# A change to a kernel

A Trainium2 kernel in raw Bass. Each change is traced through the code before it is run; then its result is given, and at the end why.

## The inputs

From the reference program:

~~~python
D_MODEL = 1024
BATCH = 1
SEQ = 256
DEPTH = 1
ATT_HEADS = 8
HEAD_DIM = 64
ATT_WIDTH = ATT_HEADS * HEAD_DIM
MOBA_BLOCK = 256
MOBA_TOPK = 3
MOBA_QCHUNK = 32
REL_BUCKETS = 32
REL_MAX_DIST = 128
SSM_WIDTH = D_MODEL // 2
SSM_GROUP = 16
SSM_GROUPS = SSM_WIDTH // SSM_GROUP
SSM_STATE = 64
DT_MIN = 1e-3
DT_MAX = 1e-1
N_BRANCH = 2
IN_WIDTH = 3 * ATT_WIDTH + SSM_WIDTH + N_BRANCH * D_MODEL
N_EXPERTS = 32
TOP_K = 4
D_FF = D_MODEL
SWIGLU_ALPHA = 1.702
SWIGLU_LIMIT = 7.0
MOE_BLOCK = 256
RMS_EPS = 1e-6
N_MOD = 6
kernel_name = "hybrid_s5_moba_moe_adaln_block"
_drawn_inputs = setup_inputs
def setup_inputs(seed: int = 0) -> dict:
    key = jax.random.key(seed)
    ks = iter(jax.random.split(key, 32))
    f32 = jnp.float32
    L, D, G, P, C = DEPTH, D_MODEL, SSM_GROUPS, SSM_STATE, SSM_GROUP
    def nrm(shape, scale):
        return jax.random.normal(next(ks), shape, f32) * scale
    return {
        "x": nrm((BATCH, SEQ, D), 1.0),
        "c": nrm((BATCH, D), 1.0),
        "rel_bias": nrm((REL_BUCKETS, ATT_HEADS), 0.5),
        "w_ada": nrm((L, D, N_MOD * D), 0.5 * D ** -0.5),
        "b_ada": nrm((L, N_MOD * D), 0.02),
        "g_pre_mix": 1.0 + nrm((L, D), 0.05),
        "g_post_mix": 1.0 + nrm((L, D), 0.05),
        "g_pre_ffn": 1.0 + nrm((L, D), 0.05),
        "g_post_ffn": 1.0 + nrm((L, D), 0.05),
        "w_in": nrm((L, D, IN_WIDTH), D ** -0.5),
        "ssm_a_re": -0.5 + nrm((L, G, P), 0.01),
        "ssm_a_im": math.pi * jnp.arange(P, dtype=f32)[None, None, :] + nrm((L, G, P), 0.01),
        "ssm_log_dt": jax.random.uniform(next(ks), (L, G), f32,
                                         minval=math.log(DT_MIN), maxval=math.log(DT_MAX)),
        "ssm_b_re": nrm((L, G, P, C), (2 * C) ** -0.5),
        "ssm_b_im": nrm((L, G, P, C), (2 * C) ** -0.5),
        "ssm_c_re": nrm((L, G, C, P), (2 * P) ** -0.5 * 4.0),
        "ssm_c_im": nrm((L, G, C, P), (2 * P) ** -0.5 * 4.0),
        "ssm_d": nrm((L, SSM_WIDTH), 1.0),
        "w_glu": nrm((L, SSM_WIDTH, 2 * SSM_WIDTH), SSM_WIDTH ** -0.5),
        "w_ssm_out": nrm((L, SSM_WIDTH, D), SSM_WIDTH ** -0.5),
        "w_att_out": nrm((L, ATT_WIDTH, D), ATT_WIDTH ** -0.5),
        "w_out": nrm((L, D, D), D ** -0.5),
        "w_router": nrm((L, D, N_EXPERTS), D ** -0.5),
        "b_router": nrm((L, N_EXPERTS), 0.01),
        "w_exp_in": nrm((L, N_EXPERTS, D, 2 * D_FF), D ** -0.5),
        "b_exp_in": nrm((L, N_EXPERTS, 2 * D_FF), 0.01),
        "w_exp_out": nrm((L, N_EXPERTS, D_FF, D), D_FF ** -0.5),
        "b_exp_out": nrm((L, N_EXPERTS, D), 0.01),
    }
def setup_inputs(seed=0):
    import zlib
    import numpy as np
    out = dict(_drawn_inputs(seed))
    spreads = {}
    factors = {'g_post_ffn': 4.236,
     'ssm_a_re': 6.972,
     'b_router': 4.014,
     'b_exp_in': 8.0,
     'b_exp_out': 8.0}
    for name, (base, spread) in spreads.items():
        noise = np.random.default_rng([zlib.crc32(name.encode()), seed]).standard_normal(out[name].shape)
        drawn = base * np.exp(spread * noise) if base else spread * noise
        out[name] = __import__('jax').numpy.asarray(drawn.astype(out[name].dtype))
    for name, factor in factors.items():
        out[name] = (out[name] * factor).astype(out[name].dtype)
    return out
~~~

## The kernel

This version passes the check below. Parts that the changes do not touch are left out, as marked.

~~~python
from contextlib import ExitStack
import math
import numpy as np
import concourse.bass as bass
from concourse import mybir
F32 = mybir.dt.float32
F32R = mybir.dt.float32r
I32 = mybir.dt.int32
U32 = mybir.dt.uint32
ALU = mybir.AluOpType
ACT = mybir.ActivationFunctionType
AX = mybir.AxisListType.X
P = 128
D = 1024
T = 256
# ... lines 16 to 19 left out
SW = D // 2
KS = SW // P
GROUPS, GC, GP = 32, 16, 64
ST = GROUPS * GP // P
BUCKETS, MAX_DIST = 32, 128
NE, TOPK, FF = 32, 4, 1024
CAP = {"F": 96, "B": P, "H": P // 2, "Q": P // 4}
UNIT = P // 2
LIMIT, ALPHA = 7.0, 1.702
EPS = 1e-6
MASKED = -1.0e30
NOWHERE = 1000.0
GELU_C = math.sqrt(2.0 / math.pi)
ROUND = 12582912.0
C_ID, C_ONE, C_TRI, C_IOTA = 0, P, 2 * P, 3 * P
C_EVEN = 4 * P
C_ODD = C_EVEN + 1
C_KEY = C_ODD + 1
C_KEYC = C_KEY + NE
C_E = C_KEYC + 1
C_RANK = C_E + 1
C_HALF = C_RANK + NE
C_DIAG = C_HALF + P
C_HOT = C_DIAG + NE
N_HOT = 2 * T - 1
C_N = C_HOT + N_HOT
MIX = ["sc1a", "sh1a", "u", "sc1b", "sh1b", "q", "gt1a", "k", "gt1b", "v", "sh2a", "sh2b", "sc2a", "sc2b",
       "ga0", "ga1", "gs0", "gs1", "gt2a", "glu", "gt2b", "ao", "so", "wo0", "wo1"]
ADA = ["sc1a", "sh1a", "sc1b", "sh1b", "gt1a", "gt1b", "sh2a", "sh2b", "sc2a", "sc2b", "gt2a", "gt2b"]
ADA_BANK = [6, 7, 6, 7, 6, 7, 0, 1, 2, 3, 0, 1]
COLUMNS = [n for n, name in enumerate(ADA) if name[:2] in ("sc", "sh")]
FIRST_ROW = ADA.index("gt1a")
ADA_ROW = {n: 2 * ["sh1", "sc1", "gt1", "sh2", "sc2", "gt2"].index(n[:3]) + (n[3] == "b") for n in ADA}
MIX_SLOTS = 4
PW = 4096
GATHERS = ["F", "QQHH", "HHH", "QBQ", "HHH", "QBQ", "HHH", "QBQ", "HHH", "QBQ", "HQQ"]
KIND = "".join(GATHERS)
FIRST_OF = [sum(map(len, GATHERS[:g])) for g in range(len(GATHERS) + 1)]
GROUP_OF = [g for g, kinds in enumerate(GATHERS) for _ in kinds]
assert len(KIND) == NE and KIND[0] == "F"
WIDTH = [sum(CAP[k] for k in kinds) for kinds in GATHERS]
COLUMN = [sum(CAP[KIND[q]] for q in range(FIRST_OF[GROUP_OF[p]], FIRST_OF[GROUP_OF[p] + 1])
              if "FBHQ".index(KIND[q]) < "FBHQ".index(KIND[p]) or (KIND[q] == KIND[p] and q < p)) for p in range(NE)]
XE_W = max(WIDTH)
BY_SIZE = [p for kind in "FBHQ" for p in range(NE) if KIND[p] == kind]
N_BIG, N_HALF = KIND.count("B"), KIND.count("H")
SLOTS = 15
SLOT_W = 2048
SLOT_AT = [8, 9, 10, 11, 2, 3, 4, 5, 6, 7, 0, 1, 12, 13, 14]
def parts(g):
    n = 4 if WIDTH[g] <= 128 else 2
    return [(g, k, n) for k in range(0, KD, n)]
ROUNDS = parts(0)
FIRST_ROUNDS = len(ROUNDS)
ROUNDS_AT = {p: [] for p in range(NE)}
# ... lines 75 to 81 stand in the diff
CHUNK = [sum(2 if q in "FB" else 1 for q in KIND[:p]) for p in range(NE + 1)]
LOADS = [(0, "in", k) for k in range(8)] + [(0, "out", k) for k in range(4)] + [(1, "in", k) for k in range(8)]
for p in range(2, NE):
    LOADS += [(p, "in", k) for k in range(8)] + [(p - 1, "out", k) for k in range(4)]
LOADS += [(NE - 1, "out", k) for k in range(4)]
LOAD = {what: n for n, what in enumerate(LOADS)}
PASSES = -(-(T - CAP["Q"]) // UNIT)
FILLS = []
for name in MIX[:MIX.index("glu")] + ["ao", "glu", "so"]:
    if name in ("glu", "ao"):
        FILLS += [(name, b, "act") for b in range(4)]
    elif name == "so":
        FILLS += [(name, b, "dve") for b in range(4)]
    elif name not in ADA and name[:2] != "wo":
        FILLS += [(name, b, "act") for b in range(2)]
FILLS += [(f"wo{n}", a, "dve") for a in range(TT) for n in range(2)]
FILL = {(name, b): f for f, (name, b, _) in enumerate(FILLS)}
def used_up(n):
    return 1 + max(f for f, (name, _, _) in enumerate(FILLS) if name == MIX[n])
def emptied(f):
    who = FILLS[f][2]
    return who, sum(x[2] == who for x in FILLS[:f + 1])
def constants():
    c = np.zeros((P, C_N), np.float32)
    c[:, C_ID:C_ID + P] = np.eye(P)
    c[:, C_ONE:C_ONE + P] = 1.0
    c[:, C_TRI:C_TRI + P] = np.triu(np.ones((P, P)), 1)
    c[:, C_IOTA:C_IOTA + P] = np.arange(P)[None, :]
    exact = BUCKETS // 2
    for j in range(N_HOT):
        dist = T - 1 - j
        if dist < 0:
            c[BUCKETS, C_HOT + j] = 1.0
            continue
        large = exact + int(np.float32(np.log(np.float32(max(dist, 1)) / np.float32(exact)))
                            / np.float32(math.log(MAX_DIST / exact)) * np.float32(BUCKETS - exact))
        c[dist if dist < exact else min(large, BUCKETS - 1), C_HOT + j] = 1.0
    even = (np.arange(P) // GC) % 2 == 0
    c[:, C_EVEN] = even
    c[:, C_ODD] = ~even
    e = np.arange(NE)
    key = np.where(e == 0, 65536.0, -e)
    c[:, C_KEY:C_KEY + NE] = key
    c[:, C_KEYC] = key[np.arange(P) % NE]
    c[:, C_E] = np.arange(P) % NE
    c[:, C_RANK + np.array(BY_SIZE)] = np.arange(NE)
    c[:, C_DIAG:C_DIAG + NE] = (np.arange(P)[:, None] % NE) == e[None, :]
    c[:, C_HALF:C_HALF + P] = (np.arange(P)[:, None] // 64) == (np.arange(P)[None, :] // 64)
    return c
class Steps:
    def __init__(self, eng, sem):
        self.eng, self.sem, self.n, self.at = eng, sem, 0, 0
    def do(self, ins):
        ins.then_inc(self.sem, 1)
        self.n += 1
    def settle(self):
        self.eng.wait_ge(self.sem, self.at + self.n)
def build(nc, x, c, rel_bias, w_ada, b_ada, g_pre_mix, g_post_mix, g_pre_ffn, g_post_ffn, w_in,
# ... lines 140 to 143 left out
    with ctx:
# ... lines 145 to 175 left out
        psum = ctx.enter_context(nc.psum_tensor("psum", [P, 8, 512], F32))
        bank = [psum[:, i, :] for i in range(8)]
        bu_re, bu_im = psum[:, 0:2, 0:T], psum[:, 0:2, T:2 * T]
        at = [0]
# ... lines 180 to 249 left out
        rgT = routing(T)[0:2 * NE, :]
# ... lines 251 to 264 left out
        b2all = b2_place[NE:2 * NE, :]
# ... lines 266 to 285 left out
        sums = little(2)
# ... lines 287 to 335 left out
        gathered, xe_in, pick_turned, pickT_ready = sem("gathered"), sem("xe_in"), sem("pick_turned"), sem("pickT_ready")
# ... lines 337 to 339 left out
        acc_ready = sem("acc_ready")
        x_pick, x_gathered, x_in_place, x_up, x_g, x_u, x_th, x_act, x_turned, x_aT, x_y, x_copied, x_done = (
            sem(f"x_{n}") for n in ("pick", "gathered", "in_place", "up", "g", "u", "th", "act", "turned", "aT", "y",
# ... lines 343 to 366 left out
        def acc(a, n):
            return bank[4 + n][:, a * 256:(a + 1) * 256]
# ... lines 369 to 411 left out
        def _(sp):
# ... lines 413 to 457 left out
            first = slice(0, 1)
            for n in range(4):
                load(n, first)
            for name, s in (("ao", 1), ("so", 2), ("wo0", 3), ("wo1", 0)):
# ... lines 462 to 464 left out
                load(n, first)
                load(n + 1, first)
# ... lines 467 to 488 left out
        def _(pool):
# ... lines 490 to 556 left out
            pool.dma_start(b2all, b_exp_out[0]).then_inc(moe_in, 16)
# ... lines 558 to 581 left out
        def _(pe):
# ... lines 583 to 595 left out
            def ada_parts(n):
# ... lines 597 to 607 left out
                for k in range(KD):
                    q = k % 4
                    mm = pe.matmul(o[32 * q:32 * q + 32, :], cond_b[:, k, :], w[:, k, :], start=k < 4, stop=n in COLUMNS and k >= 4,
                                   tile_position=(0, 32 * q), skip_group_check=True)
                for q in range(0 if n in COLUMNS else 4):
                    v = slice(P * q, P * q + P)
                    mm = pe.matmul(o[32 * q:32 * q + 32, v], ident[:, r:r + 32], b_rows[:, v], start=False, stop=True,
                                   tile_position=(0, 32 * q), skip_group_check=True)
# ... lines 616 to 671 left out
            for half in range(2):
# ... lines 673 to 680 left out
                for b in range(2):
                    out_u = free_bank(FILL[("u", b)])
                    for m in range(2):
                        for n, k in enumerate((4 * half, 4 * half + 2, 4 * half + 1, 4 * half + 3)):
# ... lines 685 to 687 left out
                            mm = pe.matmul(out_u[:, m * T:(m + 1) * T], wu[:, k, col:col + P], hT[:, k, :],
                                           start=half == 0 and m == 0 and n == 0, stop=half == 1 and n == 3,
                                           skip_group_check=True)
# ... lines 691 to 693 left out
            def inputs_to_states(n):
# ... lines 695 to 700 left out
                for r in range(2):
                    for m in range(2):
                        st = 2 * n + m
                        j, q = st // 4, st % 4
                        mm = pe.matmul(bank[m][:, r * T:(r + 1) * T], BT[32 * q:32 * q + 32, r, j, :],
                                       uT[32 * q:32 * q + 32, j, :], start=True, stop=True,
                                       tile_position=(32 * q, 0))
                mm.then_inc(bu_done, 1)
            def states_to_outputs(n):
# ... lines 710 to 715 left out
                for m in range(2):
# ... lines 717 to 719 left out
                    pe.matmul(o, CT[:, 0, j, 32 * q:32 * q + 32], xre[n % 2][:, m * T:(m + 1) * T],
                              start=True, stop=False, tile_position=(0, 32 * q))
                    mm = pe.matmul(o, CT[:, 1, j, 32 * q:32 * q + 32], xim[n % 2][:, m * T:(m + 1) * T],
                                   start=False, stop=True, tile_position=(0, 32 * q))
# ... lines 724 to 737 left out
            def scores(h):
# ... lines 739 to 744 left out
                for a in range(TT):
                    mm = pe.matmul(o[:, a * P:a * P + (a + 1) * P], qT[r:r + 64, h // 2, a * P:(a + 1) * P],
                                   kT[r:r + 64, h // 2, 0:(a + 1) * P], start=True, stop=True,
                                   tile_position=(r, 0))
# ... lines 749 to 758 left out
            def values(h):
# ... lines 760 to 766 left out
                pe.matmul(o, vv[:, 0, h * HD:(h + 1) * HD], pt_m[h % 2][:, 0:T], start=True, stop=False,
                          tile_position=(0, r))
                pe.matmul(o[:, P:T], vv[:, 1, h * HD:(h + 1) * HD], pt_m[h % 2][:, T:3 * P],
                          start=False, stop=True, tile_position=(0, r)).then_inc(pv_done, 1)
# ... lines 771 to 821 left out
            def logits(a):
                pe.wait_ge(router_ready, 1)
                for k in range(KD):
                    if k % 4 == 0:
                        pe.wait_ge(rT_ready, 2 * a + k // 4 + 1)
                    mm = pe.matmul(bank[a][:, 0:NE], rT[:, k, a * P:(a + 1) * P], wr_scaled[:, k, :],
                                   start=k == 0, stop=k == KD - 1)
                mm.then_inc(logit_done, 1)
            for name in ("wo0", "wo1"):
                tokens(name, 0, aoT)
            tokens("wo0", 1, aoT)
            pe.wait_ge(ada_emptied, len(ADA))
            turn_x1(0)
            logits(0)
            tokens("wo1", 1, aoT)
            pe.wait_ge(mask_ready, 1)
            pe.matmul(bank[3][:, 0:NE], tri, msk[:, 0, :], start=True, stop=True, skip_group_check=True)
            for v in (slice(NE, 2 * NE), slice(2 * NE, 3 * NE)):
                pe.matmul(bank[3][:, v], ones, msk[:, 0, :], start=False, stop=False, skip_group_check=True)
            turn_x1(1)
            logits(1)
            pe.wait_ge(mask_ready, 2)
            pe.matmul(bank[3][:, NE:2 * NE], tri, msk[:, 1, :], start=False, stop=True, skip_group_check=True)
            pe.matmul(bank[3][:, 2 * NE:3 * NE], ones, msk[:, 1, :], start=False, stop=True, skip_group_check=True
                      ).then_inc(rank_done, 1)
            def gather(n, out_b):
                g, k0, k_n = ROUNDS[n]
                pe.wait_ge(pick_ready, g + 1)
                pe.wait_ge(normed, 2 * TT)
                w = WIDTH[g]
                for j in range(k_n):
                    k = k0 + j
                    for a in range(TT):
                        mm = pe.matmul(out_b[:, j * w:(j + 1) * w], h2[:, a, k * P:(k + 1) * P], pick[:, g % 2, a, 0:w],
                                       start=a == 0, stop=a == TT - 1)
                mm.then_inc(gathered, 1)
            pe.wait_ge(moe_in, 80)
            for n in range(FIRST_ROUNDS):
                gather(n, bank[4 + n])
                if n == 0:
                    pe.wait_ge(rg_ready, 1)
                    for a in range(TT):
                        mm = pe.transpose(bank[2][0:2 * NE, a * P:(a + 1) * P], rg[:, a, :], ident)
                    mm.then_inc(rg_turned, 1)
            pe.wait_ge(pos_ready, 1)
            pe.matmul(bank[1][0:1, 2 * NE:3 * NE], cst[0:NE, C_E:C_E + 1], pos[0:NE, :], start=True, stop=True
                      ).then_inc(order_done, 1)
            pe.wait_ge(rgT_ready, 1)
            pe.wait_ge(order_ready, 1)
            for a in range(TT):
                pe.matmul(bank[0][:, a * NE:(a + 1) * NE], rgT[0:NE, a * P:(a + 1) * P], pos[0:NE, :],
                          start=True, stop=True)
            for a in range(TT):
                mm = pe.matmul(bank[1][:, a * NE:(a + 1) * NE], rgT[NE:2 * NE, a * P:(a + 1) * P], pos[NE:2 * NE, :],
                               start=True, stop=True)
# ... lines 877 to 883 stand in the diff
                                  start=a == 0, stop=False, skip_group_check=True)
            left = [None]
            def shared_bank(copied, count):
                if left[0]:
                    pe.wait_ge(*left[0])
                left[0] = (copied, count)
                return bank[3]
            def arrived(p, which, k):
                n = LOAD[(p, which, k)]
                pe.wait_ge(w_in_sem[n % SLOTS], 16 * (n // SLOTS + 1))
                return slot_w(n % SLOTS), w_free[n % SLOTS]
            def up(p, h):
                c = CHUNK[p] + h
                if c:
                    pe.wait_ge(u_ready, c)
                if p > 1:
                    pe.wait_ge(y_copied, p - 1)
                g = GROUP_OF[p]
                pe.wait_ge(xe_in, THROUGH[g])
                rows = xe[:, g % 2, :, COLUMN[p]:COLUMN[p] + CAP[KIND[p]]]
                for k in range(8):
                    w, free = arrived(p, "in", k)
                    for b in range(2):
                        if is_big(p):
                            mm = pe.matmul(bank[b], rows[:, k, :], w[:, FF * b + 512 * h:FF * b + 512 * h + 512],
                                           start=k == 0, stop=False, skip_group_check=True)
                        elif KIND[p] == "H":
                            for n in range(2):
                                mm = pe.matmul(bank[b][64 * n:64 * n + 64, :], rows[:, k, :],
                                               w[:, FF * b + 512 * n:FF * b + 512 * n + 512], start=k == 0, stop=False,
                                               tile_position=(0, 64 * n), skip_group_check=True)
                        else:
                            for n in range(4):
                                mm = pe.matmul(bank[0][32 * n:32 * n + 32, 256 * b:256 * b + 256], rows[:, k, :],
                                               w[:, FF * b + 256 * n:FF * b + 256 * n + 256], start=k == 0 and b == 0, stop=False,
                                               tile_position=(0, 32 * n), skip_group_check=True)
                    if h == 1 or not is_big(p):
                        mm.then_inc(free, 1)
                pe.wait_ge(sel_ready, p + 1)
                for b in range(2):
                    if KIND[p] == "Q":
                        for i in range(2):
                            mm = pe.matmul(bank[0][:, 256 * b:256 * b + 256], sel[:, p % 2, i * P:(i + 1) * P],
                                           b1_hl[:, 512 * b + 256 * i:512 * b + 256 * i + 256], start=False, stop=i == 1,
                                           skip_group_check=True)
                    else:
                        half = slice(64 * h, 64 * h + 64) if is_big(p) else slice(0, P)
                        mm = pe.matmul(bank[b], sel[half, p % 2, 0:P], b1_hl[half, 512 * b:512 * b + 512],
                                       start=False, stop=True, skip_group_check=True)
                mm.then_inc(up_done, 1)
            def up_first():
                pe.wait_ge(order_ready, 2)
                pe.wait_ge(pos_ready, 1)
                for k in range(8):
                    pe.wait_ge(xe_in, 1 + k // ROUNDS[0][2])
                    w, free = arrived(0, "in", k)
                    for b in range(2):
                        for n in range(2):
                            pe.matmul(bank[b][64 * n:64 * n + 64, :], xe[:, 0, k, 0:64],
                                      w[:, FF * b + 512 * n:FF * b + 512 * n + 512], start=k == 0, stop=False,
                                      tile_position=(0, 64 * n), skip_group_check=True)
                    for b in range(2):
                        for n in range(4):
                            mm = pe.matmul(bank[2][32 * n:32 * n + 32, 256 * b:256 * b + 256], xe[:, 0, k, 64:96],
                                           w[:, FF * b + 256 * n:FF * b + 256 * n + 256], start=k == 0 and b == 0, stop=False,
                                           tile_position=(0, 32 * n), skip_group_check=True)
                    mm.then_inc(free, 1)
                pe.wait_ge(sel_ready, 1)
                for b in range(2):
                    mm = pe.matmul(bank[b], sel[:, 0, 0:P], b1_hl[:, 512 * b:512 * b + 512], start=False, stop=True,
                                   skip_group_check=True)
                mm.then_inc(up_done, 1)
                for b in range(2):
                    for i in range(2):
                        mm = pe.matmul(bank[2][:, 256 * b:256 * b + 256], sel[:, 1, i * P:(i + 1) * P],
                                       b1_hl[:, 512 * b + 256 * i:512 * b + 256 * i + 256], start=False, stop=i == 1,
                                       skip_group_check=True)
                mm.then_inc(up_done, 1)
            def down_first(s):
                w, free = arrived(0, "out", s)
                for j in range(2):
                    first, last = s == 0 and j == 0, s == 3 and j == 1
                    for n in range(2):
                        pe.matmul(bank[2][64 * n:64 * n + 64, :], aT[:, 0, 2 * (s % 2) + j, 64 * (s // 2):64 * (s // 2) + 64],
                                  w[:, D * j + 512 * n:D * j + 512 * n + 512], start=first, stop=last,
                                  tile_position=(0, 64 * n), skip_group_check=True)
                    for n in range(4):
                        mm = pe.matmul(bank[3][32 * n:32 * n + 32, 0:256], aT[:, 1, j, 32 * s:32 * s + 32],
                                       w[:, D * j + 256 * n:D * j + 256 * n + 256], start=first, stop=last,
                                       tile_position=(0, 32 * n), skip_group_check=True)
                mm.then_inc(y_ready if s == 3 else free, 1)
            def turn_act(p, h):
                c = CHUNK[p] + h
                if KIND[p] == "F":
                    out_b = bank[h]
                else:
                    out_b = shared_bank(aT_ready, c + 1)
                pe.wait_ge(act_ready, c + 1)
                for s in range(act_width(p, h) // 256):
                    for j in range(2):
                        q = 2 * s + j
                        mm = pe.transpose(out_b[:, q * P:(q + 1) * P], act_t[:, c % 2, 256 * s + j:256 * s + 256:2], ident)
                mm.then_inc(act_turned, 1)
            def down(p, s):
                c = CHUNK[p] + (s // 2 if is_big(p) else 0)
                if s == 0:
                    if p:
                        pe.wait_ge(y_copied, p)
                    if is_big(p):
                        pe.wait_ge(u_ready, CHUNK[p + 1] + 1)
                if s % 2 == 0:
                    pe.wait_ge(aT_ready, c + 1)
                w, free = arrived(p, "out", s)
                for j in range(2):
                    first, last = s == 0 and j == 0, s == 3 and j == 1
                    if KIND[p] == "Q":
                        for n in range(4):
                            mm = pe.matmul(bank[2][32 * n:32 * n + 32, 0:256], aT[:, c % 4, j, 32 * s:32 * s + 32],
                                           w[:, D * j + 256 * n:D * j + 256 * n + 256], start=first, stop=last,
                                           tile_position=(0, 32 * n), skip_group_check=True)
                        continue
                    lhs = aT[:, c % 4, 2 * (s % 2) + j, :]
                    for n in range(2):
                        rhs = w[:, D * j + 512 * n:D * j + 512 * n + 512]
                        if is_big(p):
                            mm = pe.matmul(bank[(2, 0)[n]], lhs, rhs, start=first, stop=last, skip_group_check=True)
                        else:
                            mm = pe.matmul(bank[2][64 * n:64 * n + 64, :], lhs[:, 64 * (s // 2):64 * (s // 2) + 64], rhs,
                                           start=first, stop=last, tile_position=(0, 64 * n), skip_group_check=True)
                if s == 3:
                    mm.then_inc(y_ready, 1)
                else:
                    mm.then_inc(free, 1)
            def turn_pick(p, h=0):
                n = PICKS[p] + h
                out_b = shared_bank(pickT_ready, n + 1)
                pe.wait_ge(pick_g_ready, n + 1)
                for a in range(TT):
                    mm = pe.transpose(out_b[:, a * P:(a + 1) * P], pick_g[:, a, :], ident)
                mm.then_inc(pick_turned, 1)
# ... lines 1024 to 1029 stand in the diff
                        turned = pickT_of(p, h)[:, a * P:(a + 1) * P]
                        for n in range(4):
                            m = 2 * (n % 2) + n // 2 if kind == "H" else n
                            rows = {"B": slice(0, P), "H": slice(64 * (m // 2), 64 * (m // 2) + 64),
                                    "Q": slice(32 * m, 32 * m + 32)}[kind]
                            col = 0 if kind == "Q" else 256 * (m % 2)
                            y = y_out[rows, (c + (m // 2 if kind == "B" else 0)) % 4, col:col + 256]
# ... lines 1037 to 1044 stand in the diff
            pe.wait_ge(b1_ready, 2)
            up_first()
            for r in range(len(ROUNDS_AT[0])):
                gather(next(gathers), bank[4 + r])
            turn_pick(0, 0)
            pe.wait_ge(u_ready, 1)
            turn_act(0, 0)
            turn_act(0, 1)
            pe.wait_ge(u_ready, 2)
            pe.wait_ge(pickT_ready, 1)
            pe.wait_ge(aT_ready, 2)
            for s in range(4):
                down_first(s)
            left[0] = (y_copied, 1)
            for p in range(1, NE):
# ... lines 1060 to 1067 stand in the diff
                    if p > 1:
                        down(p - 1, s)
                    if s < len(ROUNDS_AT[p]):
                        n = next(gathers)
# ... lines 1072 to 1081 stand in the diff
            pe.wait_ge(route_ready, 1)
            more = pe.value_load(flag[0:1, 0:1], min_val=0, max_val=1)
            with pe.If(more > 0):
                with pe.Fori(0, PASSES * NE) as f:
                    pe.wait_ge(x_pick, f + 1)
                    for k in range(8):
                        for a in range(TT):
                            pe.matmul(bank[3][:, k * 64:k * 64 + 64], h2[:, a, k * P:(k + 1) * P], pick[:, 0, a, 0:64],
                                      start=a == 0, stop=a == TT - 1)
                    for a in range(TT):
                        mm = pe.transpose(bank[2][:, a * P:(a + 1) * P], pick_g[:, a, :], ident)
                    mm.then_inc(x_gathered, 1)
                    pe.wait_ge(x_in_place, f + 1)
                    for s in range(8):
                        pe.wait_ge(w_in_sem[s], f * 16 + 16 * (sum(n % SLOTS == s for n in range(len(LOADS))) + 1))
                        for b in range(2):
                            for n in range(2):
                                pe.matmul(bank[b][64 * n:64 * n + 64, :], xe[:, 0, s, 0:64],
                                          slot_w(s)[:, FF * b + 512 * n:FF * b + 512 * n + 512], start=s == 0, stop=False,
                                          tile_position=(0, 64 * n), skip_group_check=True)
                    for b in range(2):
                        mm = pe.matmul(bank[b], sel[:, 0, 0:P], b1_hl[:, 512 * b:512 * b + 512], start=False, stop=True,
                                       skip_group_check=True)
                    mm.then_inc(x_up, 1)
                    pe.wait_ge(x_act, f + 1)
                    for s in range(2):
                        for j in range(2):
                            q = 2 * s + j
                            mm = pe.transpose(bank[3][:, q * P:(q + 1) * P], act_t[:, 0, 256 * s + j:256 * s + 256:2], ident)
                    mm.then_inc(x_turned, 1)
                    pe.wait_ge(x_aT, f + 1)
                    for s in range(4):
                        pe.wait_ge(w_in_sem[8 + s], f * 16 + 16 * (sum(n % SLOTS == 8 + s for n in range(len(LOADS))) + 1))
                        for j in range(2):
                            for n in range(2):
                                mm = pe.matmul(bank[2][64 * n:64 * n + 64, :],
                                               aT[:, 0, 2 * (s % 2) + j, 64 * (s // 2):64 * (s // 2) + 64],
                                               slot_w(8 + s)[:, D * j + 512 * n:D * j + 512 * n + 512],
                                               start=s == 0 and j == 0, stop=s == 3 and j == 1, tile_position=(0, 64 * n),
                                               skip_group_check=True)
                    mm.then_inc(x_y, 1)
                    pe.wait_ge(x_copied, f + 1)
                    for a in range(TT):
                        for n in range(4):
                            rows = slice(64 * (n // 2), 64 * (n // 2) + 64)
                            mm = pe.matmul(acc(a, n), pickT[rows, 0, a * P:(a + 1) * P],
                                           y_out[rows, 0, 256 * (n % 2):256 * (n % 2) + 256],
                                           start=False, stop=True, tile_position=(rows.start, 0), skip_group_check=True)
                    mm.then_inc(x_done, 1)
        @block.scalar
        def _(act):
            act.dma_start(vrow[16:24, :], c.rearrange("o (k p) -> (o k) p", p=P)).then_inc(vec_in, 16)
            act.dma_start(ldt_in, ssm_log_dt[0].rearrange("(s a) -> s a", a=2)).then_inc(vec_in, 16)
            act.dma_start(vrow[24:28, :], ssm_d.rearrange("o (k p) -> (o k) p", p=P)).then_inc(vec_in, 16)
            act.dma_start(vrow[28:44, :], ssm_a_re[0].rearrange("(s a) p -> s (a p)", a=2)).then_inc(vec_in, 16)
            act.dma_start(vrow[44:60, :], ssm_a_im[0].rearrange("(s a) p -> s (a p)", a=2)).then_inc(vec_in, 16)
# ... lines 1138 to 1181 left out
            for m, dst in enumerate((BT, CT)):
                act.wait_ge(bc_turned, m + 1)
                for r in range(2):
                    last = act.activation(dst[:, r, :, :].rearrange("p j s -> p (j s)"), bank[2 * m + r], ACT.Copy)
                last.then_inc(bc_ready, 1)
# ... lines 1187 to 1258 left out
            act.activation(rgT, bank[2][0:2 * NE, 0:T], ACT.Copy).then_inc(rgT_ready, 1)
            def rows_in(n, in_b):
                act.wait_ge(gathered, n + 1)
                g, k0, k_n = ROUNDS[n]
                for k in range(k0, k0 + k_n):
                    last = act.activation(xe[:, g % 2, k, 0:WIDTH[g]], in_b[:, (k - k0) * WIDTH[g]:(k - k0 + 1) * WIDTH[g]],
                                          ACT.Identity, bias=x_shift[:, k:k + 1], scale=x_scale[:, k:k + 1])
                last.then_inc(xe_in, 1)
# ... lines 1267 to 1280 left out
            def y_in(p):
                act.wait_ge(y_ready, p + 1)
                for h in range(2 if KIND[p] in "FB" else 1):
                    w = act_width(p, h)
                    src = bank[2 + h] if KIND[p] == "F" else bank[(2, 0)[h]]
                    last = act.activation(y_out[:, (CHUNK[p] + h) % 4, 0:w], src[:, 0:w], ACT.Copy)
                last.then_inc(y_copied, 1)
# ... lines 1288 to 1291 left out
            for r in range(len(ROUNDS_AT[0])):
# ... lines 1293 to 1300 left out
            for p in range(1, NE):
# ... lines 1302 to 1304 left out
                for _ in ROUNDS_AT[p]:
# ... lines 1306 to 1334 left out
        def _(dve):
# ... lines 1336 to 1412 left out
            for r, (a, b, op) in enumerate(((0, 1, ALU.subtract), (1, 0, ALU.add))):
                V.do(tt(b_tmp, b_in[:, a, :, :], over_c(zre), ALU.mult))
                chain(tt(b_tmp2, b_in[:, b, :, :], over_c(zim), ALU.mult))
                for g in range(2):
                    rows = slice(64 * g, 64 * g + 64)
                    last = tt(b_bar[rows, r, :, GC * g:GC * g + GC], b_tmp[rows], b_tmp2[rows], op)
                    if r == 0 or g == 0:
                        chain(last)
            last.then_inc(bc_padded, 1)
            for r in range(2):
                for g in range(2):
                    last = ts(c_pad[:, r, :, 64 * g:64 * g + 64], c_in[:, r, :, :], cst[:, C_EVEN + g:C_EVEN + g + 1],
                              1.0 if r == 0 else -1.0, ALU.mult, ALU.mult)
            last.then_inc(bc_padded, 1)
# ... lines 1427 to 1471 left out
            def scan(n):
# ... lines 1473 to 1475 left out
                for m in range(2):
                    decay = rho[:, 2 * n + m:2 * n + m + 1].broadcast_to([P, T])
                    for z in (zr, zi):
                        v = z[:, m * T:(m + 1) * T]
                        last = dve.tensor_tensor_scan(v, decay, v, 0.0, ALU.mult, ALU.add)
                        if m == 0 or z is zr:
                            V.do(last)
                last.then_inc(z_ready, 1)
# ... lines 1484 to 1618 left out
            def pick_rows(g):
                if g >= 2:
                    dve.wait_ge(gathered, THROUGH[g - 2])
                for kind in "BHQ":
                    places = [p for p in range(FIRST_OF[g], FIRST_OF[g + 1]) if KIND[p] == kind]
# ... lines 1624 to 1628 left out
                    for a in range(TT):
                        rows = rowp[:, a, places[0]:places[-1] + 1:step]
                        V.do(tt(pick[:, g % 2, a, col:col + n * cap].rearrange("p (e s) -> p e s", e=n),
                                spread(iota[:, 0:cap], n), rows.rearrange("p (e o) -> p e o", o=1).broadcast_to([P, n, cap]),
                                ALU.is_equal))
                picked()
            def pick_gates(p, h=0):
                if p or h:
                    dve.wait_ge(pick_turned, PICKS[p] + h)
                cap = CAP[like(p, h)]
                nth = iota[:, 64 * h:64 * h + cap]
                for a in range(TT):
                    last = ts(pick_g[:, a, :].rearrange("p (o s) -> p o s", s=cap), spread(nth, P // cap),
                              rowp[:, a, p:p + 1], gatp[:, a, p:p + 1], ALU.is_equal, ALU.mult)
                    if a == 0:
                        V.do(last)
                last.then_inc(pick_g_ready, 1)
            def select(p):
                if p:
                    dve.wait_ge(up_done, CHUNK[max(p - 1, 1)])
                for h in range(2 if KIND[p] == "F" else 1):
                    mask = {"B": ones, "H": cst[:, C_HALF:C_HALF + P], "Q": quart[:, :]}[like(p, h)]
                    last = ts(sel[:, (p + h) % 2, 0:mask.shape[1]], mask, pos[:, p:p + 1], None, ALU.mult)
                last.then_inc(sel_ready, 1)
            def chunk(p, h):
                c = CHUNK[p] + h
                dve.wait_ge(up_done, c + 1)
                if c:
                    dve.wait_ge(act_ready, c)
                w = act_width(p, h)
                gate = bank[2] if c == 1 else bank[0]
                upper = gate[:, 256:512] if w == 256 else bank[1]
                g, u, th = g_c[:, 0:w], u_c[:, 0:w], th_c[:, 0:w]
                ts(g, gate[:, 0:w], LIMIT, None, ALU.min).then_inc(g_ready, 1)
                ts(u, upper, LIMIT, -LIMIT, ALU.min, ALU.max).then_inc(u_ready, 1)
                dve.wait_ge(g_ready, c + 1)
                dve.wait_ge(u_ready, c + 1)
                chain(stt(u, u, 1.0, g, ALU.add, ALU.mult))
                dve.wait_ge(gate_th, c + 1)
                if c >= 2:
                    dve.wait_ge(act_turned, c - 1)
                stt(act_t[:, c % 2, 0:w], th, 1.0, u, ALU.add, ALU.mult).then_inc(act_ready, 1)
            dve.wait_ge(over_done, 1)
            chain(ts(m1[0:1, 0:1], bank[6][0:1, 0:1], 0.5, None, ALU.is_gt))
            dve.tensor_copy(flag[0:1, 0:1], m1[0:1, 0:1]).then_inc(route_ready, 1)
            pick_gates(0)
            dve.wait_ge(b1_ready, 2)
            select(0)
            pick_rows(1)
            chunk(0, 0)
            chunk(0, 1)
            pick_gates(0, 1)
            select(1)
            for p in range(1, NE):
                if p in FIRST_OF and GROUP_OF[p] + 1 < len(GATHERS):
                    pick_rows(GROUP_OF[p] + 1)
                pick_gates(p)
                if p + 1 < NE:
                    select(p + 1)
                chunk(p, 0)
                if is_big(p):
                    chunk(p, 1)
            dve.wait_ge(route_ready, 1)
            more = dve.value_load(flag[0:1, 0:1], min_val=0, max_val=1)
            with dve.If(more > 0):
                dve.wait_ge(acc_ready, 1)
                for n in range(PASSES):
                    for p in range(NE):
                        shift = CAP[KIND[p]] + n * UNIT
                        q = n * NE + p
                        V.do(ts(rowx[:, :, q:q + 1], rowp[:, :, p:p + 1], -float(shift), None, ALU.add))
                    V.do(dve.tensor_copy(gatx[:, :, n * NE:(n + 1) * NE], gatp))
                    V.do(dve.tensor_copy(posx[:, n * NE:(n + 1) * NE], pos))
                V.settle()
                dve.sem_inc(x_done, 1)
                with dve.Fori(0, PASSES * NE) as f:
                    dve.wait_ge(x_done, f + 1)
                    for a in range(TT):
                        row = rowx[:, a, bass.ds(f, 1)]
                        ts(pick[:, 0, a, 0:UNIT], iota[:, 0:UNIT], row, None, ALU.is_equal)
                        ts(pick_g[:, a, :].rearrange("p (o s) -> p o s", o=2), spread(iota[:, 0:UNIT], 2), row,
                           gatx[:, a, bass.ds(f, 1)], ALU.is_equal, ALU.mult)
                    ts(sel[:, 0, 0:P], cst[:, C_HALF:C_HALF + P], posx[:, bass.ds(f, 1)], None, ALU.mult).then_inc(x_pick, 1)
                    dve.wait_ge(x_up, f + 1)
                    ts(g_c, bank[0], LIMIT, None, ALU.min).then_inc(x_g, 1)
                    ts(u_c, bank[1], LIMIT, -LIMIT, ALU.min, ALU.max).then_inc(x_u, 1)
                    dve.wait_ge(x_u, 2 * f + 1)
                    stt(u_c, u_c, 1.0, g_c, ALU.add, ALU.mult).then_inc(x_u, 1)
                    dve.wait_ge(x_u, 2 * f + 2)
                    dve.wait_ge(x_th, f + 1)
                    stt(act_t[:, 0, :], th_c, 1.0, u_c, ALU.add, ALU.mult).then_inc(x_act, 1)
                dve.wait_ge(x_done, PASSES * NE + 1)
            dve.wait_ge(acc_ready, 1)
            dve.drain()
            dve.sem_inc(normed, TT)
            dve.wait_ge(squares, 4 * TT)
            for a in range(TT):
                dve.wait_ge(rstd_ready, 3 * TT + a + 1)
                stt(y_fin[:, a, :].rearrange("p (b n) -> p b n", b=4), psum[:, 4:8, 256 * a:256 * a + 256], rstd[:, a:a + 1],
                    row_g2.rearrange("p (b n) -> p b n", b=4), ALU.mult, ALU.mult).then_inc(scaled, 1)
                dve.wait_ge(scaled, 1 + a)
                tt(xs[:, a, :], xs[:, a, :], y_fin[:, a, :], ALU.add).then_inc(out_ready, 1)
_INS = ["x", "c", "rel_bias", "w_ada", "b_ada", "g_pre_mix", "g_post_mix", "g_pre_ffn", "g_post_ffn", "w_in",
        "ssm_a_re", "ssm_a_im", "ssm_log_dt", "ssm_b_re", "ssm_b_im", "ssm_c_re", "ssm_c_im", "ssm_d", "w_glu",
        "w_ssm_out", "w_att_out", "w_out", "w_router", "b_router", "w_exp_in", "b_exp_in", "w_exp_out", "b_exp_out"]
def kernel(**inputs):
    import concourse.bacc as _bacc
    from concourse.bass_utils import run_bass_kernel_spmd as _run
    nc = _bacc.Bacc("TRN2", target_bir_lowering=False, num_devices=1)
    arrays, args = {}, []
    for name in _INS:
        a = np.ascontiguousarray(inputs[name])
        arrays[f"in_{name}"] = a
        args.append(nc.dram_tensor(f"in_{name}", a.shape, mybir.dt.from_np(a.dtype), kind="ExternalInput").ap())
    arrays["in_const"] = constants()
    args.append(nc.dram_tensor("in_const", (P, C_N), F32, kind="ExternalInput").ap())
    args.append(nc.dram_tensor("bias_line", (HEADS, N_HOT), F32, kind="Internal").ap())
    args.append(nc.dram_tensor("bias_rows", (HEADS, P, 512), F32, kind="Internal").ap())
    args.append(nc.dram_tensor("out_0", (1, T, D), F32, kind="ExternalOutput").ap())
    build(nc, *args)
    r = _run(nc, [arrays], core_ids=[0])
    return r.results[0]["out_0"]
~~~

## The check

Each version is built for the chip and then run in the instruction-level simulator with its race detector on. The run must end, and the outputs must be finite and agree with the reference within bounds. A version can fail by a data race, a semaphore race, a deadlock, NaN or inf, wrong values, a read of memory that it has not written, or a refusal by the build. The simulator fills memory that was never written with NaN and refuses most reads of bytes that still belong to an earlier tile.

## Change 1, to the kernel above

~~~diff
--- before.py
+++ after.py
@@ -75,7 +75,8 @@
 for g in range(len(GATHERS) - 1):
     n = -(-len(parts(g + 1)) // len(GATHERS[g]))
     for t in range(len(GATHERS[g])):
-        ROUNDS_AT[FIRST_OF[g] + t] = parts(g + 1)[n * t:n * t + n]
+        first, last = (max(t - 1, 0), t if t < len(GATHERS[g]) - 1 else t + 1) if g == 1 else (n * t, n * t + n)
+        ROUNDS_AT[FIRST_OF[g] + t] = parts(g + 1)[first:last]
         ROUNDS += ROUNDS_AT[FIRST_OF[g] + t]
 THROUGH = [sum(r[0] <= g for r in ROUNDS) for g in range(len(GATHERS))]
 PICKS = [p + (p > 0) for p in range(NE + 1)]
@@ -877,7 +878,7 @@
             mm.then_inc(order_done, 1)
             pe.wait_ge(over_ready, 1)
             pe.matmul(bank[6][0:1, 0:2], over, ones[:, 0:2], start=True, stop=True).then_inc(over_done, 1)
-            def begin_sums():
+            def output_biases():
                 for a in range(TT):
                     for n in range(4):
                         pe.matmul(acc(a, n), rgT[NE:2 * NE, a * P:(a + 1) * P], b2all[:, 256 * n:256 * n + 256],
@@ -1024,6 +1025,8 @@
             def combine(p):
                 pe.wait_ge(pickT_ready, PICKS[p + 1])
                 pe.wait_ge(y_copied, p + 1)
+                if p == 0:
+                    pe.wait_ge(xe_in, THROUGH[1])
                 for h in range(2 if KIND[p] == "F" else 1):
                     c, kind = CHUNK[p] + h, like(p, h)
                     for a in range(TT):
@@ -1037,8 +1040,8 @@
                             if kind == "B":
                                 mm = pe.matmul(acc(a, m), turned, y, start=False, stop=p == NE - 1, skip_group_check=True)
                             else:
-                                mm = pe.matmul(acc(a, m), turned[rows], y, start=False, stop=p == NE - 1,
-                                               tile_position=(rows.start, 0), skip_group_check=True)
+                                mm = pe.matmul(acc(a, m), turned[rows], y, start=False,
+                                               stop=p == NE - 1, tile_position=(rows.start, 0), skip_group_check=True)
                 if p == NE - 1:
                     mm.then_inc(acc_ready, 1)
             gathers = iter(range(FIRST_ROUNDS, len(ROUNDS)))
@@ -1060,8 +1063,11 @@
                 up(p, 0)
                 if p == 1:
                     turn_pick(0, 1)
+                if p == 2:
+                    turn_act(1, 0)
                     pe.wait_ge(xe_in, THROUGH[1])
-                    begin_sums()
+                    output_biases()
+                    combine(0)
                 if is_big(p - 1):
                     turn_act(p - 1, 1)
                 for s in range(4):
@@ -1072,10 +1078,12 @@
                         gather(n, shared_bank(xe_in, n + 1))
                     if s == max(2, len(ROUNDS_AT[p]) - 1):
                         turn_pick(p)
-                turn_act(p, 0)
+                if p > 1:
+                    turn_act(p, 0)
                 if is_big(p):
                     up(p, 1)
-                combine(p - 1)
+                if p > 1:
+                    combine(p - 1)
             for s in range(4):
                 down(NE - 1, s)
             combine(NE - 1)
~~~

### Trace

1. The diff by hunk.
 - Hunk 1: for `g == 1` the slice of `parts(2)` given to each expert changes. This touches `ROUNDS_AT[1..4]`, and through it `ROUNDS`, `THROUGH`, and the PE and ACT loops.
 - Hunk 2: `begin_sums` becomes `output_biases`, with the same printed body (rgT, b2all, banks 4 to 7).
 - Hunk 3: `combine(0)` gains a wait on `xe_in` for `THROUGH[1]`.
 - Hunk 4: a line break moves; the operands are the same.
 - Hunk 5: at p == 1 the biases leave. At p == 2, after `up(2, 0)`, come `turn_act(1, 0)` (bank 3, act_t), the biases and `combine(0)`.
 - Hunk 6: the end-of-iteration `turn_act(p, 0)` and `combine(p - 1)` run only for p > 1.

2. The schedule by hand. `GATHERS` gives KIND = F, QQHH, HHH, ... and FIRST_OF = 0, 1, 5, 8. WIDTH is 96, 192, 192. `parts(0)` has 2 rounds, while `parts(1)` and `parts(2)` have 4 each. For g == 1:
 - t=0 gives [0:0], t=1 gives [0:1], t=2 gives [1:2].
 - t=3 gives [2:4].
 So ROUNDS_AT[1..4] hold 0, 1, 1 and 2 rounds. All four are covered once, in order. `ROUNDS` is the same list, and THROUGH stays 2, 6, 10. ROUNDS_AT[0] still holds four, in banks 4 to 7.

3. Can an empty list or a double one upset the PE loop? At p=1 no s is below 0, and `s == max(2, -1)` still fires `turn_pick(1)` at s=2. At p=4 the gathers run at s=0 and s=1, with `turn_pick(4)` at s=2. Group 2 under the old rule already yields 2, 2, 0 (n = 2 over three experts), so both forms exist elsewhere. ACT iterates `for _ in ROUNDS_AT[p]` and therefore counts the same way. The loop lengths agree.

4. Does a later gather arrive too late or overwrite something live? `up(5, 0)` waits for `xe_in` 10, and the last two group 2 rounds are issued at p=4, before it. They read `pick` slot 0, written by `pick_rows(2)` and rewritten by `pick_rows(4)` only after `gathered` 10. Their xe slot is 0, last read by `up_first`. `gathered` rises from a later matmul on PE, and the Trainium skill says matmuls start and complete in program order. `pick_rows(3)` waits for 6. No stale or live slot is hit.

5. Bank 3 sharing, with PICKS = 0, 2, 3, 4 and CHUNK = 0, 2, 3, 4. Before the loop `left` is (y_copied, 1).
 - `turn_pick(0, 1)` waits for that and leaves (pickT_ready, 2).
 - `turn_pick(1)` waits for it and leaves (pickT_ready, 3).
 - At p=2 `turn_act(1, 0)` waits for pickT_ready 3 and leaves (aT_ready, 3).
 - The first group 2 gather at s=0 waits for aT_ready 3 and leaves (xe_in, 7).
 - `turn_pick(2)` waits for xe_in 7, and `turn_act(2, 0)` follows.
 Each user waits for the copy of the one before it. `act_turned` still counts chunks 0, 1, 2, 3 in order, since `turn_act(1, 0)` was removed at p=1 and added once.

6. Can moving `turn_act(1, 0)` behind `up(2, 0)` close a cycle? `up(2, 0)` waits for these:
 - u_ready 3 comes from DVE `chunk(1, 0)`, which needs up_done 3 and act_ready 2.
 - y_copied 1 was already required by `turn_pick(0, 1)`.
 - xe_in 6 was already required by `up(1, 0)`.
 - sel_ready 3 comes from `select(2)`, which waits for up_done 2.
 None needs act_turned 3 or aT_ready 3. Before `chunk(1, 0)`, DVE runs `pick_gates(1)`, which waits for pick_turned 2, issued by PE at p=1. ACT may sit waiting for act_turned 3, but `up(2, 0)` needs nothing after that point. The act_ready 3 that `turn_act` needs takes gate_th 3, a step ACT has to make before that chunk's aT copy.

7. Weight slots: do loads for expert 2 depend on work now behind them? Loads 20 to 27 reuse the slots of loads 5 to 12, which are (0, in, 5..7), (0, out, 0..3) and (1, in, 0). These are consumed by `up_first`, `down_first` and `up(1, 0)`, all ahead. The printed PE order satisfies them; the SP waits are left out.

8. Act buffers while the turn is delayed. `turn_act(1, 0)` reads act_t slot 0 (c=2). The next write is `chunk(2, 0)`, c=3, slot 1, after act_turned 2. Slot 0 is rewritten by c=4 only after act_turned 3. The transpose still finds chunk 2's values. Bank 0 is a separate question: `up(2, 0)` overwrites it only after u_ready 3, behind both DVE reads on a FIFO queue.

9. What may overwrite the inputs of the delayed `combine(0)`? It reads y_out slots 0 and 1 and the pickT halves for picks 0 and 1. The next y_out write, `y_in(1)`, goes to slot 2 after y_ready 2, which `down(1, 3)` raises later. Pick 2 was already turned before `combine(0)` in the old order, and pick 3 is turned at p=2, s=2, still after it. That relative order is unchanged. `combine(0)` keeps its waits on pickT_ready 2 and y_copied 1.

10. Accumulators. Banks 4 to 7 hold the group 1 gathers until xe_in 6. `output_biases` sits behind that wait, so the banks have been copied. For a=0 each of the four banks gets `start=True`, clearing its bits. For a=1 `start=False` lands on cleared columns and overwrites. `combine(0)` then adds with `start=False`. Each bank is begun once, before every sum: `combine(0)` runs at p=2, `combine(1)` at its end, later ones in order, and `combine(NE - 1)` last with `stop=True`. The new wait in `combine(0)` is already met and changes no values.

11. Do rgT and b2all survive one expert longer? Their definitions go through `routing(T)` and `b2_place`, whose placement is left out, as is most of the ACT loop order. The added printed work between the old and new points is `up(2, 0)` and the chunk 2 turn. These write banks 0 and 3 on PE and, through ACT, aT slot 2. No printed line places the two tensors in such memory. This stays a modest open risk.

12. Names: `begin_sums` has its only printed call replaced, so no dangling call shows. The local `first, last` in the module loop collides with nothing later. No semaphore gains a second incrementer.

13. Weighing: no printed line shows a race, a cycle, a lost sum or an illegal operand. The riskiest new access is the delayed `output_biases` and `combine(0)` on banks 4 to 7. It is closed by the xe_in wait for 6 ahead of it, and by `y_in(1)` depending on `down(1, 3)`. The remaining doubt is the unseen ACT order and the tensor placement. The forecast is that the version passes.

Verdict before the run: it passes the check (chance of passing: 86 in 100).

### Result

The version failed with a data race.

~~~text
PsumBankConflict: PSUM bank conflict (core 0): PE WRITE(psum) and the earlier PE WRITE(psum) both use PSUM bank 4, partitions 0-31, and nothing orders them: the earlier instruction is PE instruction #1061 and engine PE is only synchronized with PE instructions through #986. PSUM collision: two Tensor Engine matmuls from different row tiles (stationary operands at SBUF partitions 32 and 0, tiling mode 32x128) write the same PSUM bank quadrant (partitions 0-127 and 0-127) without ordering. The PE array runs different row tiles of one tiling mode concurrently; on trn2 this is NRT error 1004 (PSUM_COLLISION) at 4 or more fp32 columns per matmul and silently wrong sums at 1-2 columns.
Prior Instruction I-4388 :  PE Matmult out=[dt.float32@psum_set+2304:[[4096, 128], [1, 256]]] in=[dt.float32@b1_b2_set+66560:[[2048, 32], [1, 256]], dt.float32@route_set+65920:[[2048, 32], [1, 128]]] start_tensor_calc=False stop_tensor_calc=False tile_size=(32, 128) tile_position=(32, 0) 
Current Instruction I-4403 :  PE Matmult out=[dt.float32@psum_set+2048:[[4096, 128], [1, 256]]] in=[dt.float32@b1_b2_set+512:[[2048, 32], [1, 256]], dt.float32@pickT_set+512:[[768, 32], [1, 128]]] start_tensor_calc=False stop_tensor_calc=False tile_size=(32, 128) tile_position=(0, 0) 
~~~

## Trying a fix

The earlier write, I-4388, is the bias matmul for `a` = 1 of `output_biases`: stationary `rgT` from partition 32, output at bank 4, column 256. The current write, I-4403, is the first `"Q"` matmul of `combine(0)` (`h` = 1, `a` = 0, `n` = 0): `pickT` rows 0 to 31, bank 4, column 0. Both use tiling mode 32x128, in row tiles 32 and 0. Banks 6 and 7 repeat this; bank 5 uses tile 32 twice. At p == 1, `turn_act(1, 0)` separated the two by waiting for `pickT_ready` 3, raised after a later PE transpose was copied. Hunk 5 removed that gap. The repair can be a PE completion after the biases returned before `combine(0)`. Placing `turn_act(1, 0)` between them, then waiting for `aT_ready` 3, supplies it without a new semaphore. Later printed combines keep each bank's row tile per mode.

~~~diff
--- before.py
+++ after.py
@@ -1065,7 +1065,8 @@
                     turn_pick(0, 1)
                 if p == 2:
-                    turn_act(1, 0)
                     pe.wait_ge(xe_in, THROUGH[1])
                     output_biases()
+                    turn_act(1, 0)
+                    pe.wait_ge(aT_ready, CHUNK[1] + 1)
                     combine(0)
                 if is_big(p - 1):
~~~

`act_turned` 3 now comes from a transpose behind all bias matmuls, and `aT_ready` 3 follows its copy, so `combine(0)` starts with the biases complete. The wait should add no cycle: `down(1, 0)` demands the same count directly afterwards, and `combine(0)` raises nothing. Bank 3 users and counts keep their order. The remaining risk is a second fault in left-out ACT lines or in the placement of `rgT`, read later than in the original; that is modest. Chance of passing: 86 in 100.

The patched version passed the check.

The run confirms that the wait for `aT_ready` 3, fed by a transpose issued after the biases, removes the reported conflict in the simulator; the patched version was not run on a chip. It cures the fault and keeps the change's later biases and its schedule of gathers. It gives up issuing `turn_act(1, 0)` before the biases and any overlap of `combine(0)` with that copy. The printed code shows no other place to mend.

## Why change 1 failed

Two TensorE writes from different row tiles of one tiling mode into one bank and quadrant need synchronization; queue order is not enough. The rule is in the Trainium skill's PSUM page. Before the change, `turn_pick(1)` waited for `xe_in` 7, fed by a gather issued after the biases.

That page gives error 1004 for overlap. Eight H matmuls with 64-row tiles stand between the pair; whether it overlaps on a chip is not run.

The trace in hindsight. Step 10 went wrong: "`combine(0)` then adds with `start=False`" checked accumulation flags and took issue order as enough. It did not compare the row tiles of the two groups or ask which wait proves the biases complete. Step 9 had already listed two of the waits, `pickT_ready` 2 and `y_copied` 1, both met by work older than the biases. Step 13 then called the access closed by `xe_in` 6, which covers only the gathers, and by the order of `y_in(1)`, which covers only `y_out`. Its "no printed line shows a race" was false: the printed slices give both groups, and no printed wait stands for the biases.

Steps 1 and 3 noted the move and the empty list at p=1, but not that the gather and `turn_pick(1)` no longer stood between the biases and `combine(0)`. The old `turn_act(1, 0)`, with its wait for `pickT_ready` 3, was a second cover. The patched version restores a cover of that kind.

Step 11 also omitted `turn_pick(1)` from the work between the old and new points.

To carry over. When TensorE writes move next to each other, compare the operands' start partitions in SBUF for each PSUM bank and quadrant that both write. If the row tiles differ in one tiling mode, find, between the two writes, an explicit drain of TensorE or a wait on TensorE fed by a matmul or transpose that is the earlier write or is issued after it.
